# A change to a kernel

A Trainium2 kernel in raw Bass. Each change is traced through the code before it is run; then its result is given, and at the end why.

## The inputs

From the reference program:

~~~python
D_MODEL = 1024
BATCH = 1
SEQ = 512
DEPTH = 2
N_MIXERS = 4
D_FF = 2816
NORM_EPS = 1e-6
N_SUBLAYERS = 3
N_ADA = 3 * N_SUBLAYERS
POOL_WINDOWS = (2, 4, 8, 16)
POOL_GROUP = D_MODEL // len(POOL_WINDOWS)
POOL_MAX_W = max(POOL_WINDOWS)
FOX_HEADS = 16
FOX_HEAD_DIM = D_MODEL // FOX_HEADS
FOX_BLOCK = 128
S5_GROUP = 16
S5_GROUPS = D_MODEL // S5_GROUP
S5_STATE = 64
S5_DT_MIN = 1e-3
S5_DT_MAX = 1e-1
CONV_WIDTH = 3
LAYERS_PER_MIXER = tuple(len(range(m, DEPTH, N_MIXERS)) for m in range(N_MIXERS))
HEAD_DIM = 64
A_HEADS = 8
B_HEADS = 4
DILATED_CONFIGS = ((128, 1), (512, 4), (2048, 16))
MAX_WINDOW = 2048
Q_BLOCK = 128
A_WIDTH = A_HEADS * HEAD_DIM
B_QK_WIDTH = B_HEADS * 2 * HEAD_DIM
B_V_WIDTH = B_HEADS * 2 * HEAD_DIM
ATTN_IN = 3 * A_WIDTH + 2 * B_QK_WIDTH + B_V_WIDTH
ATTN_OUT = A_WIDTH + B_V_WIDTH
ATTN_SPLITS = (A_WIDTH, 2 * A_WIDTH, 3 * A_WIDTH, 3 * A_WIDTH + B_QK_WIDTH, 3 * A_WIDTH + 2 * B_QK_WIDTH)
LRU_WIDTH = D_MODEL
LRU_BLOCKS = 8
def setup_inputs(seed=0):
    out = dict(first_inputs(seed))
    for name, value in second_inputs(seed + 1).items():
        if name != "x":
            out[name + "_2"] = value
    return out
def setup_inputs(seed=0):
    import zlib
    import numpy as np
    out = dict(_drawn_inputs(seed))
    spreads = {}
    factors = {'norm_g': 3.893,
     'pool_scale': 3.228,
     'fox_q_gain': 8.0,
     'fox_k_gain': 8.0,
     'attn_norm_2': 3.626,
     'a_q_norm_2': 32.708,
     'a_k_norm_2': 40.372,
     'b_q_norm_2': 7.292,
     'b_k_norm_2': 7.352,
     'b_sub_norm_2': 157.857,
     'b_lam_q1_2': 32.448,
     'b_lam_k1_2': 200.0,
     'rec_norm_2': 20.439,
     'rec_conv_b_2': 13.783,
     'rec_gate_a_b_2': 58.646,
     'rec_gate_x_b_2': 57.278,
     'ffn_norm_2': 18.45,
     'ffn_conv_b_2': 31.924}
    for name, (base, spread) in spreads.items():
        noise = np.random.default_rng([zlib.crc32(name.encode()), seed]).standard_normal(out[name].shape)
        drawn = base * np.exp(spread * noise) if base else spread * noise
        out[name] = __import__('jax').numpy.asarray(drawn.astype(out[name].dtype))
    for name, factor in factors.items():
        out[name] = (out[name] * factor).astype(out[name].dtype)
    return out
~~~

## The kernel

This version passes the check below. Parts that the changes do not touch are left out, as marked.

~~~python
from contextlib import ExitStack, nullcontext
import numpy as np
import concourse.bass as bass
from concourse import mybir
F32, F32R, BF16, I32 = mybir.dt.float32, mybir.dt.float32r, mybir.dt.bfloat16, mybir.dt.int32
ALU = mybir.AluOpType
ACT = mybir.ActivationFunctionType
S, D, KT = 512, 1024, 8
DFF, FFN2 = 2816, 3072
NSUB = 6
ADA = 3 * D
EPS = 1e-6
# ... lines 13 to 19 left out
BLOCKS = [(kt, qt) for kt in range(4) for qt in range(kt, 4)]
# ... lines 21 to 29 left out
SUM_SLOT = 3
# ... lines 31 to 38 left out
_COLS = [("adab", NSUB * 24), ("ng", NSUB * KT), ("cond", KT), ("pscale", KT), ("attn_norm", KT), ("rec_norm", KT),
# ... lines 40 to 56 left out
def cols(h):
    return slice(0, S) if h is None else slice(HALF * h, HALF * h + HALF)
# ... lines 59 to 124 left out
    for st, after in zip(plan, plan[1:] + [None]):
# ... lines 126 to 129 left out
def build(nc, A, out, upto=None):
    plan, NCH = make_plan(upto)
    ctx = ExitStack()
    with ctx:
# ... lines 134 to 152 left out
        with ExitStack() as temps:
            WK = sb("WK", [128, 4, S], F32, temps)
# ... lines 155 to 158 left out
        PTS = sb("PTS", [128, 20, 128])
# ... lines 160 to 162 left out
        ident = sb("ident", [128, 128])
# ... lines 164 to 170 left out
        st4 = sb("st4", [128, 6, 4])
# ... lines 172 to 175 left out
        Z = sb("Z", [128, 4, 4])
        rz = sb("rz", [128, 4, 4])
# ... lines 178 to 180 left out
        QB = arena[:, 0:4096].rearrange("p (k t) -> p k t", k=KT)
        KB = arena[:, 4096:8192].rearrange("p (k t) -> p k t", k=KT)
        VB = arena[:, 8192:12288].rearrange("p (k c) -> p k c", k=4)
        XIN = QB.rearrange("p k t -> p (k t)").rearrange("p (a c) -> p a c", a=4)
        ROOT0 = WK[:, 3, :]
# ... lines 186 to 191 left out
        OT = accf[:, 5120:6144].rearrange("p (s q w) -> p s q w", s=2, q=4)
        OT_flat = lambda pair: OT[:, pair % 2, :, :].rearrange("p q w -> p (q w)")
        TB = [TBb[:, :], piece[:, 0:1280], TBa[:, 0, :], TBa[:, 1, :]]
        SQ_JUNK = piece[:, 1280:1536].bitcast(BF16).rearrange("p (q w) -> p q w", q=4)
        ZT = arena[:, 0:4096].rearrange("p (a c) -> p a c", a=4)
        acc_tiles = acc[:, :, :].rearrange("p a c -> p (a c)").rearrange("p (k t) -> p k t", k=12)
        spare_tiles = piece[:, :].rearrange("p (k t) -> p k t", k=3)
        def lru_r(t):
            o = (4096 if t < 4 else 10240) + 512 * (t % 4)
            return arena[:, o:o + 512]
        def lru_i(t):
            return acc_tiles[:, t, :]
        def lru_t(t):
            if t >= 6:
                return bands[:, 512 * (t % 2):512 * (t % 2) + 512]
            return (SG, PR, HT)[t // 2][:, t % 2, :]
        def lru_a(t):
            return arena[:, 512 * (t - 2):512 * (t - 2) + 512] if 2 <= t < 6 else spare_tiles[:, t % 2, :]
        XOUT = acc_tiles[:, 0:8, :].rearrange("p k t -> p (k t)").rearrange("p (a c) -> p a c", a=4)
        lru_x = spare_tiles[:, 2, :]
        def gelu_at(i):
            return acc_tiles[:, 8:12, :] if i == 0 else WK[:, :, :]
        PS = [ctx.enter_context(nc.psum_tensor(f"PS{i}", [128, 4, 512], F32)) for i in range(2)]
        def plain(fox, i):
            return fox or i >= COMBINED
        def tile_of(fox, i):
            return i if fox else SECOND[i]
        def before(pair, a, b):
            n = min(max(pair - PAIRS, 0), COMBINED)
            return a * (pair - n) + b * n
        def t_rounds(fox, i):
# ... lines 223 to 228 stand in the diff
        raw_full = [sem(f"raw_full{r}") for r in range(RING)]
        ada0_in = [sem(f"ada0_in{i}") for i in range(8)]
        ada_in = [sem(f"ada_in{i}") for i in range(ADA_RING)]
        bias_in = [sem(f"bias_in{i}") for i in range(4)]
        hi_done, lo_done, chunk_used, bank_free = (sem(n) for n in (
            "hi_done", "lo_done", "chunk_used", "bank_free"))
        ident_in, cond_in, mods_in, rest_in, bands_in = (sem(n) for n in (
            "ident_in", "cond_in", "mods_in", "rest_in", "bands_in"))
        x_in = [sem(f"x_in{i}") for i in range(2)]
        ones_done, identb_done, bonesr_done, first_squares, x_copied, root_kept = (sem(n) for n in (
            "ones_done", "identb_done", "bonesr_done", "first_squares", "x_copied", "root_kept"))
        x_copied_vec, x_copied_late = (sem(n) for n in ("x_copied_vec", "x_copied_late"))
        cond_act, cond_wide, cond_done, ada0_step, ada_step = (sem(n) for n in (
            "cond_act", "cond_wide", "cond_done", "ada0_step", "ada_step"))
        xt_done, x_ready, sq_ready, sq_added, sq_used, mean_ready = (sem(n) for n in (
            "xt_done", "x_ready", "sq_ready", "sq_added", "sq_used", "mean_ready"))
        tile_done = sem("tile_done")
        seed_ready, root_ready, rb_ready = (sem(n) for n in (
            "seed_ready", "root_ready", "rb_ready"))
        ht_done, hh_done, h_ready, vec_step, act_step = (sem(n) for n in (
            "ht_done", "hh_done", "h_ready", "vec_step", "act_step"))
        gate_act, act_hi, a_ready, conv_base, tap_done, prod = (sem(n) for n in (
            "gate_act", "act_hi", "a_ready", "conv_base", "tap_done", "prod"))
        qk_square, qk_stat, qk_var, qk_root, qk_done, v_half = (sem(n) for n in (
            "qk_square", "qk_stat", "qk_var", "qk_root", "qk_done", "v_half"))
        qk_hi, qk_lo, f_read, f_wide = (sem(n) for n in ("qk_hi", "qk_lo", "f_read", "f_wide"))
        f_neg, f_exp, f_log, cum_done, cum_out = (sem(n) for n in (
            "f_neg", "f_exp", "f_log", "cum_done", "cum_out"))
        score_done, s_ready, p_ready, tr_done, pt_act, pt_vec = (sem(n) for n in (
            "score_done", "s_ready", "p_ready", "tr_done", "pt_act", "pt_vec"))
        pv_done, pv_read, sub_normed, o_turned, o_hi, o_ready = (sem(n) for n in (
            "pv_done", "pv_read", "sub_normed", "o_turned", "o_hi", "o_ready"))
        bias_masked, rz_ready, combined, sub_summed, rz_spread, rz_copied = (sem(n) for n in (
            "bias_masked", "rz_ready", "combined", "sub_summed", "rz_spread", "rz_copied"))
# ... lines 263 to 281 left out
        def root_bank(ps, h):
            return ps[:, 2 + h, 0:HALF] if h is not None else ps[:, 2:4, 0:HALF]
        def P(name, i=0, n=1):
            c = COL[name] + i
            return par[:, c:c + n]
        def attn_scales(fox):
            return [0, 0, 1, 1] if fox else [2, 3, 4, 5]
        def qk_dst(fox, i):
            if fox:
                return (QB if i < 2 else KB)[:, 4 * (i % 2):4 * (i % 2) + 4, :]
            return (QB if i % 2 == 0 else KB)[:, 4 * (i // 2):4 * (i // 2) + 4, :]
        block = ctx.enter_context(nc.Block())
        @block.sync
        def _(sp):
            x_rows = A["x"].rearrange("b (a p) c -> p (b a) c", p=128)
            nmod = COL["cond"]
            sp.dma_start(P("cond", 0, KT), A["params"][:, nmod:nmod + KT]).then_inc(cond_in, 16)
            sp.dma_start(ident[:, :], A["ident"]).then_inc(ident_in, 16)
# ... lines 300 to 302 left out
            def load(c, slot):
                sp.dma_start(raw[:, slot, :], A["stream"][c, :, :]).then_inc(raw_full[slot], 16)
# ... lines 305 to 344 left out
        def _(pl):
# ... lines 346 to 356 left out
            for st in plan:
                if st["kind"] == "attend":
                    if st["fox"]:
                        pl.wait_ge(rest_in, 48)
                        pl.wait_ge(cum_done, 1)
                        for qt in range(4):
                            pl.dma_start(negcum[:, SEG[qt]:SEG[qt + 1]], HT[0:HEADS, 0, 0:128 * (qt + 1)]).then_inc(cum_out, 16)
                        pl.wait_ge(cum_out, 64)
                    for i in range(PAIRS):
# ... lines 366 to 370 left out
                        for u in range(2):
                            h, slot = 2 * tile_of(st["fox"], i) + u, 2 * (pair % 2) + u
                            if st["fox"]:
                                pl.dma_start(TB[slot], negcum[h:h + 1, :].broadcast_to((128, SEG[4]))).then_inc(bias_in[slot], 16)
                            else:
                                table = h if h < 8 else 8 + (h - 8) // 2
                                pl.dma_start(TB[slot], A["alibi"][table, :, :]).then_inc(bias_in[slot], 16)
                        for u in range(2) if st["fox"] else ():
                            slot = 2 * (pair % 2) + u
                            pl.wait_ge(bias_in[slot], 16 * (i // 2 + 1))
                            for qt in range(4):
                                diagonal = TB[slot][:, SEG[qt + 1] - 128:SEG[qt + 1]]
# ... lines 383 to 409 left out
        def _(act):
# ... lines 411 to 426 left out
            F(P("cond", 0, KT), P("cond", 0, KT), ACT.Silu).then_inc(cond_act, 1)
            act.wait_ge(ones_done, 1)
            F(st4[:, 5, :], ones[:, 0:4], ACT.Abs_reciprocal_sqrt)
            act.wait_ge(ident_in, 16)
            F(identb[:, :], ident[:, :], ACT.Copy).then_inc(identb_done, 1)
# ... lines 432 to 441 left out
            def first_square(a, i):
                F(WK[:, a, :] if i == 0 else (WK[:, 2, :], SH0)[a], XIN[:, a, 512 * i:512 * i + 512], ACT.Square,
                  accum_out=st4[:, 3 + i, a:a + 1]).then_inc(first_squares, 1)
            def square(nm, k, h=None):
# ... lines 446 to 452 left out
                slot = (i - 1) % 3 if i >= 1 and k else SUM_SLOT
                F(WK[:, slot, cols(h)], X[:, k, cols(h)], ACT.Square).then_inc(sq_ready, 1)
            def seed(nm, h):
                act.wait_ge(mean_ready, norm_at(nm, h))
                a = slice(2 * h, 2 * h + 2) if nm["n"] else slice(0, 4)
                F(st4[:, 1, a], st4[:, 0, a], ACT.Abs_reciprocal_sqrt).then_inc(seed_ready, 1)
# ... lines 459 to 498 left out
            def pair_exp(pair, i, rounds):
                n = 0
                for rnd, qts in enumerate(ROUNDS):
                    for u in range(2):
                        for qt in qts:
# ... lines 504 to 506 left out
                            slot = 2 * (pair % 2) + u
                            act.wait_ge(s_ready, 8 * pair + n)
                            if n == 1 and pair >= 2:
                                act.wait_ge(rz_ready, pair - 1)
                            seg = SP_[:, slot, SEG[qt]:SEG[qt + 1]]
                            F(seg, seg, ACT.Exp, bias=NM[:, slot, qt:qt + 1], scale=-1.0,
                              accum_out=Z[:, slot, qt:qt + 1]).then_inc(p_ready, 1)
            def turned_copies(pair, i, fox, g):
# ... lines 515 to 517 left out
                for r, (bank, mine) in enumerate(t_rounds(fox, i)):
                    n = min(4, 10 * (1 + plain(fox, i)) - m)
                    if mine:
                        act.wait_ge(tr_done, before(pair, 5, 3) + r + 1)
                        F(PTS[:, m:m + n, :], attend_bank(bank, g)[:, 0:128 * n], ACT.Copy).then_inc(pt_act, 1)
                    m += n
            def hidden_group(st, e, g, c_end, cv, j, dt, it):
# ... lines 525 to 527 left out
                else:
                    for t in range(4):
# ... lines 530 to 535 left out
                        F(WK[:, t, :], PS[g % 2][:, t, :], ACT.Identity, bias=b, scale=w2).then_inc(conv_base, 1)
                    act.wait_ge(bank_free, g + 1 + it * 2)
                    F(SG[:, :, :], WK[:, 0:2, :], ACT.Gelu_apprx_tanh).then_inc(gate_act, 1)
# ... lines 539 to 544 left out
            for st in plan:
# ... lines 546 to 625 left out
                elif kind == "attproj":
                    def square_hi(idx, t):
                        act.wait_ge(qk_square, idx + 1)
                        F(SH[:, t, :], WK[:, t, :], ACT.Copy).then_inc(qk_hi, 1)
                    for i in range(4):
# ... lines 631 to 643 left out
                        for t in range(4):
# ... lines 645 to 647 left out
                            F(WK[:, t, :], PS[g % 2][:, t, :], ACT.Square).then_inc(qk_square, 1)
# ... lines 649 to 673 left out
                elif kind == "attend":
                    p0, fox = st["a"] // 2, st["fox"]
                    for i in range(2, PAIRS + 2):
                        if i < PAIRS:
                            pair_exp(p0 + i, i, (0,))
                        if plain(fox, i - 2):
# ... lines 680 to 682 left out
                            F(OT_flat(p0 + i - 2), attend_bank(7, g), ACT.Copy).then_inc(rz_copied, 1)
                        if i < PAIRS:
                            pair_exp(p0 + i, i, (1,))
                        if 4 <= i < 4 + COMBINED and not fox:
                            act.wait_ge(o_turned, i - 4 + 1)
                            F(HH[:, SECOND[i - 4], :], attend_bank(TURN_BANK, g), ACT.Copy, scale=gains[:, 6:7]).then_inc(o_hi, 1)
# ... lines 689 to 694 left out
                        if plain(fox, i - 2):
                            F(HH[:, tile_of(fox, i - 2), :], OT_flat(b), ACT.Copy).then_inc(o_hi, 1)
                        else:
# ... lines 698 to 701 left out
                            for qt in range(4):
                                F(SQ_JUNK[:, qt, :], OT[:, b % 2, qt, :], ACT.Square, accum_out=SZ[:, b % 2, qt:qt + 1])\
                                    .then_inc(sub_summed, 1)
                elif kind == "rec":
                    c0, g0 = c, g
                    def rec_base(t):
                        col = COL["recconv"] + t * 5
                        F(WK[:, t % 4, :], PS[(g0 + t // 4) % 2][:, t % 4, :], ACT.Identity, bias=par[:, col + 4:col + 5],
                          scale=par[:, col + 3:col + 4]).then_inc(rc_base, 1)
                    def rec_hi(t):
                        act.wait_ge(rc_conv, t + 1)
                        F(AH[:, t, :], WK[:, t % 4, :], ACT.Copy).then_inc(rc_hi, 1)
# ... lines 714 to 727 left out
                    def sigmoids(t0, half):
                        for t in (t0, t0 + 1):
                            ps, b = PS[(g0 + half) % 2], 2 * (t % 2)
                            F(lru_r(t), ps[:, b, :], ACT.Sigmoid, bias=P("gbias", 2 * t)).then_inc(gates_done, 1)
                            F(lru_i(t), ps[:, b + 1, :], ACT.Sigmoid, bias=P("gbias", 2 * t + 1)).then_inc(gates_done, 1)
# ... lines 733 to 812 left out
        def _(dve):
# ... lines 814 to 837 left out
            def log1p_half(w, e, z, p):
                link(TS(z, e, 2.0, None, ALU.add))
                link(nc.vector.reciprocal(z, z))
# ... lines 841 to 848 left out
            def late_constants():
                dve.wait_ge(rest_in, 48)
                link(TS(sp4[:, 0, :], P("aparam", 0, KT), -1.0, None, ALU.mult))
                link(TS(sp4[:, 6, :], sp4[:, 0, :], 0.0, None, ALU.max))
                TT(sp4[:, 0, :], sp4[:, 0, :], P("aparam", 0, KT), ALU.min).then_inc(sp_neg, 1)
                link(nc.vector.tensor_tensor_reduce(WK[:, 0, 0:64], P("lam", 0, 64), P("lam", 64, 64), 1.0, 0.0,
                                                    ALU.mult, ALU.add, lam[:, 0:1]))
                nc.vector.tensor_tensor_reduce(WK[:, 0, 64:128], P("lam", 128, 64), P("lam", 192, 64), 1.0, 0.0,
                                               ALU.mult, ALU.add, lam[:, 1:2]).then_inc(lam_dot, 1)
                for i, (nm, f) in enumerate([("fq", 0.125), ("fk", 1.0), ("aq", 0.125), ("ak", 1.0), ("bq", 0.125),
                                             ("bk", 1.0), ("bsub", 1.0 - 0.2)]):
                    TS(gains[:, i:i + 1], P(nm), f, None, ALU.mult)
# ... lines 861 to 883 left out
            def ada0_done(k):
                dve.wait_ge(ada0_step, 2 * k + 2)
                shift, scale = mod[:, 0, k:k + 1], mod[:, 0, 8 + k:9 + k]
                TT(shift, shift, P("adab", k), ALU.add)
                link(STT(scale, scale, scale0[:, k:k + 1], P("ng", k), ALU.add, ALU.mult))
            def first_square(a, i):
                junk = (SG if i == 0 else PR)[:, a % 2, :]
                src = XIN[:, a, 512 * i:512 * i + 512]
                nc.vector.tensor_tensor_reduce(junk, src, src, 1.0, 0.0, ALU.mult, ALU.add,
                                               st4[:, 3 + i, a:a + 1]).then_inc(first_squares, 1)
            def first_mean(nm):
                dve.wait_ge(first_squares, 8)
                link(TT(st4[:, 0, :], st4[:, 3, :], st4[:, 4, :], ALU.add))
                TS(st4[:, 0, :], st4[:, 0, :], 1.0 / D, EPS, ALU.mult, ALU.add).then_inc(mean_ready, 1)
# ... lines 898 to 917 left out
            def add_square(nm, k, h=None):
# ... lines 919 to 922 left out
                total = WK[:, SUM_SLOT, cols(h)]
                TT(total, total, WK[:, (i - 1) % 3, cols(h)], ALU.add).then_inc(sq_added, 1)
            def norm_mean(nm, h):
                dve.wait_ge(sq_used, norm_at(nm, h) - 1)
                a, ps = slice(2 * h, 2 * h + 2), PS[nm["g"] % 2]
                TS(st4[:, 0, a], ps[:, 2 + h, STAT + a.start:STAT + a.stop], 1.0 / D, EPS, ALU.mult, ALU.add)\
                    .then_inc(mean_ready, 1)
            def norm_root(nm, h):
                a = slice(2 * h, 2 * h + 2) if nm["n"] else slice(0, 4)
                v, y, t_ = st4[:, 0, a], st4[:, 1, a], st4[:, 2, a]
# ... lines 933 to 936 left out
            def h_scale(nm, j):
                (k, h), s = h_parts(nm)[j], nm["s"]
                gain = mod[:, s, 8 + k:9 + k] if s is not None else P(nm["gain"], nm["gcol"] + k)
# ... lines 940 to 1004 left out
            def modulation(s):
                lo = 16 if s == 0 else 0
                link(TT(mod[:, s, lo:24], mod[:, s, lo:24], P("adab", 24 * s + lo, 24 - lo), ALU.add))
                if s:
                    link(STT(mod[:, s, 8:16], mod[:, s, 8:16], 1.0, P("ng", KT * s, KT), ALU.add, ALU.mult))
# ... lines 1010 to 1012 left out
                if s == 1:
                    link(TT(gate, gate, P("pscale", 0, KT), ALU.mult))
# ... lines 1015 to 1027 left out
                        dve.wait_ge(tile_done, st["td"] + n)
                    x, p = X[:, k, cols(h)], PS[g % 2][:, k - 4, cols(h)]
                    if gate is None:
                        ins = TT(x, p, x, ALU.add)
                    else:
                        ins = STT(x, p, gate[:, k:k + 1], x, ALU.mult, ALU.add)
                    ins.then_inc(bank_free if k == 7 and h != 0 else x_ready, 1)
                for t in range(st["full"]):
                    split_until(c + chunks_to(nt, t) + RING - 1)
                    add_x(4 + t)
                    for k in (1, 2, 3, 4) if t == 0 else (4 + t,):
                        add_square(nm, k)
                norm_head(nm, add_x)
            def pair_scores(pair, i, fox, g, rounds):
                if 0 in rounds and i >= 2:
                    dve.wait_ge(tr_done, before(pair - 1, 5, 3))
                for rnd, qts in enumerate(ROUNDS):
                    for u in range(2) if rnd in rounds else ():
                        slot = 2 * (pair % 2) + u
                        if rnd == 0 and fox:
                            dve.wait_ge(bias_masked, 2 * pair + u + 1)
                        elif rnd == 0:
                            dve.wait_ge(bias_in[slot], 16 * (4 + i // 2 + 1))
                        dve.wait_ge(score_done, 6 * pair + 2 * rnd + u + 1)
                        for qt in qts:
                            w, o = 128 * (qt + 1), (128 if qt == 2 else 0)
                            nc.vector.tensor_tensor_reduce(
                                SP_[:, slot, SEG[qt]:SEG[qt + 1]], attend_bank(u + 2 * (rnd == 1), g)[:, o:o + w],
                                TB[slot][:, SEG[qt]:SEG[qt + 1]], -1.0, 3e38,
                                ALU.add, ALU.min, NM[:, slot, qt:qt + 1]).then_inc(s_ready, 1)
            def pair_sums(pair, i, fox):
# ... lines 1059 to 1065 stand in the diff
                TT(rz[:, slot + 1, :], rz[:, slot + 1, :], Z[:, slot, :], ALU.mult).then_inc(rz_ready, 1)
                dve.wait_ge(rz_ready, pair + 1)
                for qt in (3, 2, 1, 0):
                    first, second = (SP_[:, slot + u, SEG[qt]:SEG[qt + 1]] for u in range(2))
                    STT(first, second, rz[:, slot + 1, qt:qt + 1], first, ALU.mult, ALU.add).then_inc(combined, 1)
            def turned_copies(pair, i, fox, g):
                if pair >= 1:
                    dve.wait_ge(pv_done, pair)
                m = 0
                for r, (bank, on_act) in enumerate(t_rounds(fox, i)):
                    n = min(4, 10 * (1 + plain(fox, i)) - m)
                    if not on_act:
                        dve.wait_ge(tr_done, before(pair, 5, 3) + r + 1)
                        nc.vector.tensor_copy(PTS[:, m:m + n, :], attend_bank(bank, g)[:, 0:128 * n]).then_inc(pt_vec, 1)
                    m += n
            def hidden_group(st, e, g, cv, j, dt, it):
                dve.wait_ge(a_ready, e + 1 + it * 2)
                if st["conv"] is None:
                    dve.wait_ge(gate_act, e + 1 + it * 2)
                    TT(PR[:, :, :], SG[:, :, :], PS[g % 2][:, 2:4, :], ALU.mult).then_inc(bank_free, 1)
                else:
                    for tap in (1, 0):
                        sh = 2 - tap
                        for t in range(4):
                            col = COL["ffnconv"] + ((st["conv"] * 12 + j) * 4 + t) * 4 + tap
                            w = par[:, col:col + 1] if isinstance(it, int) else par[:, bass.ds(it * 32 + col, 1)]
                            dve.wait_ge(conv_base if tap else tap_done, 4 * cv + t + 1 + it * 8)
                            y = WK[:, t, sh:S]
                            ins = STT(y, PS[g % 2][:, t, 0:S - sh], w, y, ALU.mult, ALU.add)
                            if tap:
                                ins.then_inc(tap_done, 1)
# ... lines 1097 to 1099 left out
                    TT(PR[:, :, :], SG[:, :, :], WK[:, 2:4, :], ALU.mult).then_inc(prod, 1)
# ... lines 1101 to 1104 left out
            for st in plan:
                kind, c, g = st["kind"], st["c"], st["g"]
                if kind == "start":
# ... lines 1108 to 1118 left out
                    link(TS(scale0[:, :], P("adab", KT, KT), 1.0, None, ALU.add))
# ... lines 1120 to 1236 left out
                elif kind == "attproj":
                    for i in range(4):
                        c += 4
                        if st["fox"] and i == 0:
# ... lines 1241 to 1248 left out
                            link(TS(mn, PS[(g + 1) % 2][0:HEADS, 0, :], P("bf")[0:HEADS, :], None, ALU.add))
# ... lines 1250 to 1258 left out
                            nc.vector.tensor_tensor_scan(HT[0:HEADS, 0, :], ones[0:HEADS, 0:1].broadcast_to((HEADS, S)), p,
# ... lines 1260 to 1264 left out
                        for t in range(4):
                            dve.wait_ge(qk_hi, 4 * q + t + 1)
                            TT(SL[:, t, :], WK[:, t, :], SH[:, t, :].bitcast(F32), ALU.subtract).then_inc(qk_lo, 1)
                        for p in range(2):
# ... lines 1269 to 1272 left out
                            y, t = PR[:, :, :], WK[:, 2 * p:2 * p + 2, :]
# ... lines 1274 to 1298 left out
                elif kind == "attend":
                    p0, fox = st["a"] // 2, st["fox"]
                    for i in range(2, PAIRS + 2):
# ... lines 1302 to 1311 left out
                        if plain(fox, i - 2):
                            o = OT_flat(b)
                            dve.wait_ge(rz_copied, before(b + 1, 1, 0))
                            TT(o, attend_bank(6, g), o, ALU.mult).then_inc(pv_read, 1)
                        else:
                            if i >= 4:
                                dve.wait_ge(o_turned, i - 3)
                            TT(OT[:, b % 2, :, :], attend_bank(6, g).rearrange("p (q w) -> p q w", q=4),
                               rz[:, 2 * (b % 2), :].unsqueeze(2).broadcast_to((128, 4, 128)), ALU.mult)\
# ... lines 1321 to 1323 left out
                        if 3 <= i and not plain(fox, i - 3):
# ... lines 1325 to 1327 left out
                            TT(ot, ot, RS[:, b % 2, :].unsqueeze(2).broadcast_to((128, 4, 128)), ALU.mult)\
                                .then_inc(sub_normed, 1)
                        if 4 <= i < 4 + COMBINED and not fox:
                            k = SECOND[i - 4]
                            dve.wait_ge(o_hi, p0 + FINISHED[fox][i - 4])
                            STT(HL[:, k, :], attend_bank(TURN_BANK, g), gains[:, 6:7], HH[:, k, :].bitcast(F32),
# ... lines 1334 to 1336 left out
                        if plain(fox, i - 2):
                            k = tile_of(fox, i - 2)
# ... lines 1339 to 1341 left out
                elif kind == "rec":
# ... lines 1343 to 1347 left out
                    def rec_tap(t, tap):
# ... lines 1349 to 1353 left out
                        y = WK[:, t % 4, sh:S]
                        STT(y, PS[(g0 + t // 4) % 2][:, t % 4, 0:S - sh], par[:, col:col + 1], y, ALU.mult, ALU.add)\
                            .then_inc(rc_tap if tap else rc_conv, 1)
                    def rec_lo(t):
                        dve.wait_ge(rc_hi, t + 1)
                        TT(AL[:, t, :], WK[:, t % 4, :], AH[:, t, :].bitcast(F32), ALU.subtract).then_inc(rc_ready, 1)
# ... lines 1360 to 1394 left out
                    def gated_input(t):
                        dve.wait_ge(gates_done, 2 * t + 2)
                        TT(lru_i(t), lru_i(t), WK[:, t % 4, :], ALU.mult).then_inc(ix_late, 1)
# ... lines 1398 to 1449 left out
        def _(pe):
            MM = nc.tensor.matmul
            def unit(c, half, g, operands, first, last, dc=0, swap=False, lo_after=None, signal=None, after_halves=False):
# ... lines 1453 to 1457 left out
                if lo_after:
                    for j in range(4):
                        MM(PS[g % 2][:, j, :], weights(wh, j), operands(j)[0], start=first, stop=False)
                        MM(PS[g % 2][:, j, :], weights(wl, j), operands(j)[0], start=False, stop=False)
                    pe.wait_ge(*lo_after)
                    for j in range(4):
                        mm = MM(PS[g % 2][:, j, :], weights(wh, j), operands(j)[1], start=False, stop=last)
                else:
                    for j in range(4):
                        xh, xl = operands(j)
                        if swap:
                            w = slice(512 * half, 512 * half + 512)
# ... lines 1470 to 1472 left out
                        for i, (l, x) in enumerate(trio):
                            mm = MM(PS[g % 2][:, j, :], l, x, start=(first and i == 0), stop=(last and i == 2),
                                    skip_group_check=after_halves)
# ... lines 1476 to 1497 left out
            def halved_units(c, g, nm, inserts, skip_after):
                ps, m = PS[g % 2], nm["m"]
                for h in range(2):
                    for k in range(m):
# ... lines 1502 to 1510 left out
                        if first:
                            pe.wait_ge(x_ready, nm["x"])
                            for j in range(4):
                                if j == 3:
                                    pe.wait_ge(bank_free, g - 1)
                                MM(ps[:, j, cols(h)], weights(wh, j), hh, start=True, stop=False, skip_group_check=True)
                                MM(ps[:, j, cols(h)], weights(wl, j), hh, start=False, stop=False, skip_group_check=True)
                        pe.wait_ge(h_ready, at_)
                        for j in range(4):
                            o = ps[:, j, cols(h)]
                            mm = MM(o, weights(wh, j), hl, start=False, stop=False, skip_group_check=True)
                            if not first:
                                MM(o, weights(wh, j), hh, start=False, stop=False, skip_group_check=True)
                                mm = MM(o, weights(wl, j), hh, start=False, stop=False, skip_group_check=True)
# ... lines 1525 to 1532 left out
            def keep_busy(g, n):
                for _ in range(n):
                    MM(PS[g % 2][:, 1, :], identb[:, :], identb[:, :].unsqueeze(1).broadcast_to((128, 4, 128)),
                       start=True, stop=True, skip_group_check=True)
            def square_sums(nm, h):
                ps = PS[nm["g"] % 2]
                pe.wait_ge(sq_added, nm["sa"] + x_parts(nm).index((7, h)))
                for a in (2 * h, 2 * h + 1):
                    mm = MM(ps[:, 2 + h, STAT + a:STAT + a + 1], WK[:, SUM_SLOT, 128 * a:128 * a + 128], ones[:, 0:1],
                            start=True, stop=True, skip_group_check=True)
                mm.then_inc(sq_used, 1)
            def first_pair(c, g, nm):
                def part(u, r, k, w, x, start, stop):
                    for j in range(4):
                        o = 512 * (k % 2) + 128 * j
                        mm = MM(PS[(g + u) % 2][:, j, :], w[:, r, o:o + 128], x[:, k, :], start=start, stop=stop)
                    return mm
                def high(u, k):
                    cc = c + 2 * (k // 2) + u
                    pe.wait_ge(hi_done, cc + 1)
                    part(u, cc % RING, k, wh, HH, k == 0, False)
                    pe.wait_ge(lo_done, cc + 1)
                    part(u, cc % RING, k, wl, HH, False, False)
                def low(u, k):
                    cc = c + 2 * (k // 2) + u
                    pe.wait_ge(h_ready, nm["h"] + k + 1)
                    mm = part(u, cc % RING, k, wh, HL, False, k == KT - 1)
                    if k % 2:
                        mm.then_inc(chunk_used, 1)
                for k in range(KT):
                    pe.wait_ge(hh_done, nm["h"] + k + 1)
                    high(0, k)
                    if k == KT - 1:
                        low(0, k)
                    if k == 0:
                        pe.wait_ge(x_copied_late, 4)
                    high(1, k)
                    if k < KT - 1:
                        low(0, k)
                    low(1, k)
            def spread_root(nm, h):
                ps, halves = PS[nm["g"] % 2], (h,) if nm["n"] else (0, 1)
# ... lines 1575 to 1582 stand in the diff
                    pe.wait_ge(out_rows, 1)
                else:
                    pe.wait_ge(bank_free, g - 1)
                for a in range(4):
                    for k in range(4):
                        mm = nc.tensor.transpose(PS[g % 2][:, a, 128 * k:128 * k + 128],
                                                 X[:, 4 * half + k, 128 * a:128 * a + 128], ident[:, :])
                mm.then_inc(xt_done, 1)
            def last_rows(st, c, g, nt):
                pe.wait_ge(bank_free, g - 1)
                for k in range(nt):
                    r, w = (c + k // 2) % RING, slice(512 * (k % 2), 512 * (k % 2) + 512)
                    if k % 2 == 0:
                        pe.wait_ge(lo_done, c + k // 2 + 1)
                    for a in range(4):
                        t = slice(128 * a, 128 * a + 128)
                        for i, (l, x) in enumerate(((AH[:, k, t], wh[:, r, w]), (AH[:, k, t], wl[:, r, w]),
                                                    (AL[:, k, t], wh[:, r, w]))):
                            mm = MM(PS[g % 2][:, a, :], l, x, start=(k == 0 and i == 0), stop=(k == nt - 1 and i == 2))
                        if k == nt - 1:
                            mm.then_inc(tile_done, 1)
                    if k % 2 and k < nt - 1:
                        mm.then_inc(chunk_used, 1)
                    if k == 4:
                        turn_back(g + 1, 0)
                    if k == 8:
                        turn_back(g + 1, 1)
            def tilewise(st, c, g, nt, operand, ready=None):
                nm, behind = st["next"], 0
                order, signals, _ = tail_signals(nt, st["full"])
                pe.wait_ge(bank_free, g - 1)
                for t, h in order:
                    if h == 1:
                        pe.wait_ge(x_ready, x_count(nm, x_parts(nm).index((4 + t, 0))))
                    for k in range(nt):
# ... lines 1618 to 1623 left out
                            square_sums(nm, 0)
                        if h == 1 and behind == 11:
                            spread_root(nm, 0)
                        behind += h == 1
                        if ready and k == 0:
                            pe.wait_ge(*ready(t))
                        xh, xl = (x[:, cols(h)] for x in operand(t, k))
                        w = slice(128 * (b % 8), 128 * (b % 8) + 128)
                        for i, (l, x) in enumerate(((wh[:, r, w], xh), (wh[:, r, w], xl), (wl[:, r, w], xh))):
                            mm = MM(PS[g % 2][:, t, cols(h)], l, x, start=(k == 0 and i == 0),
                                    stop=(k == nt - 1 and i == 2), skip_group_check=True)
                        if b % 8 == 7 and h != 0:
                            mm.then_inc(chunk_used, 1)
                    if nm and not signals[t, h][0]:
                        mm.then_inc(tile_done, 1)
            def score_mms(pair, k, g, rounds):
                for rnd, qts in enumerate(ROUNDS):
                    for qt in qts if rnd in rounds else ():
                        w, o = 128 * (qt + 1), (128 if qt == 2 else 0)
                        for u in range(2):
                            rows = slice(64 * u, 64 * u + 64)
                            mm = MM(attend_bank(u + 2 * (rnd == 1), g)[:, o:o + w], QB[rows, k, 128 * qt:128 * qt + 128],
                                    KB[rows, k, 0:w], start=True, stop=True, skip_group_check=True)
                            if qt == qts[-1]:
                                mm.then_inc(score_done, 1)
            def value_mms(pair, i, fox, g):
                bank, slot, col = attend_bank(6, g), 2 * (pair % 2), 128 * tile_of(fox, i)
                pe.wait_ge(pt_act, before(pair + 1, 2, 2))
                if plain(fox, i):
                    pe.wait_ge(rz_ready, pair + 1)
# ... lines 1654 to 1663 stand in the diff
                    for kt in range(4):
                        for u in range(2):
                            at_, n = 10 * u + KT_AT[kt], 4 - kt
                            mm = MM(bank[64 * u:64 * u + 64, 128 * kt:512], VB[:, kt, col + 64 * u:col + 64 * u + 64],
                               PTS[:, at_:at_ + n, :].rearrange("p n q -> p (n q)"), start=(kt == 0), stop=(kt == 3),
                               skip_group_check=True)
                else:
                    for qt in range(4):
                        for kt in range(qt + 1):
                            mm = MM(bank[:, 128 * qt:128 * qt + 128], PTS[:, KT_AT[kt] + qt - kt, :], VB[:, kt, col:col + 128],
                                    start=(kt == 0), stop=(kt == qt), skip_group_check=True)
                mm.then_inc(pv_done, 1)
            def transposes(pair, i, fox, g):
                if plain(fox, i):
                    pe.wait_ge(p_ready, 8 * pair + 8)
                    blocks = [(u, kt, qt) for u in range(2) for kt, qt in BLOCKS]
                else:
                    pe.wait_ge(combined, 4 * (i + 1))
                    blocks = [(0, kt, qt) for kt, qt in BLOCKS]
                for r, (bank, _) in enumerate(t_rounds(fox, i)):
                    if bank == 6 and r < 3 and pair >= 1:
                        pe.wait_ge(pv_read, pair)
                    if r == 4 and fox:
                        pe.wait_ge(pt_act, before(pair, 2, 2) + 1)
                    if r == 3 and not fox:
                        pe.wait_ge(pt_act, before(pair, 2, 2) + 1)
                    if r == 4 and not fox:
                        pe.wait_ge(pt_vec, before(pair, 3, 1) + 1)
                    for m, (u, kt, qt) in enumerate(blocks[4 * r:4 * r + 4]):
                        mm = nc.tensor.transpose(attend_bank(bank, g)[:, 128 * m:128 * m + 128],
                                                 SP_[:, 2 * (pair % 2) + u, SEG[qt] + 128 * kt:SEG[qt] + 128 * kt + 128],
                                                 ident[:, :])
                    mm.then_inc(tr_done, 1)
            def turn_pair(pair, i, fox, g):
                pe.wait_ge(sub_normed, i + 1)
                if i:
                    pe.wait_ge(o_ready, KT - 1 + FINISHED[fox][i - 1])
                for qt in range(4):
                    mm = nc.tensor.transpose(attend_bank(TURN_BANK, g)[:, 128 * qt:128 * qt + 128],
                                             OT[:, pair % 2, qt, :], ident[:, :])
                mm.then_inc(o_turned, 1)
            def h_tile(k, j):
                return HH[:, k, :], HL[:, k, :]
            def a_tile(k, j):
                return AH[:, k, :], AL[:, k, :]
            for st in plan:
                kind, c, g, n = st["kind"], st["c"], st["g"], st["n"]
                h_ready_at = lambda k: [(h_ready, st["h"] - KT + k + 1)]
                nm = plan[plan.index(st) - 1] if kind in ("ffn", "attproj", "rec", "poolmix") else None
                if kind == "start":
                    pe.wait_ge(ident_in, 16)
# ... lines 1715 to 1722 stand in the diff
                            pe.wait_ge(x_in[k // 4], 16)
                        if k == 6:
                            pe.wait_ge(cond_done, 1)
                        for a in range(4):
                            mm = nc.tensor.transpose(PS[k // 4][:, k % 4, 128 * a:128 * a + 128],
                                                     XIN[:, a, 128 * k:128 * k + 128], ident[:, :])
                        mm.then_inc(xt_done, 1)
                elif kind == "norm":
                    if st["m"] == 0:
                        pe.wait_ge(x_copied, 3)
                        pe.wait_ge(x_copied_vec, 1)
                        spread_root(st, 0)
                        pe.wait_ge(identb_done, 1)
                        keep_busy(0, 5)
                elif kind == "ffn":
                    e = st["e"]
                    c_last = c + sum(4 * ng + nt for ng, nt in st["halves"])
                    for ng, nt in st["halves"]:
                        pairs, e2 = ng // 2, e
                        if nm:
                            if st is plan[2]:
                                first_pair(c, g, nm)
                            else:
                                group(c, g, KT, h_tile, h_ready_at, nm=nm)
                                group(c + 4, g + 1, KT, h_tile)
                            c, g, e2, pairs, nm = c + 8, g + 2, e2 + 2, pairs - 1, None
                        with pe.Fori(0, pairs) as it:
                            for u in range(2):
                                group(c + 4 * u, g + u, KT, h_tile, dc=it * 8, dg=it * 2)
                        c, g, e2 = c + 8 * pairs, g + 2 * pairs, e2 + 2 * pairs
                        if ng % 2:
# ... lines 1754 to 1764 left out
                elif kind == "poolmix":
                    for h in range(2):
                        for part in range(2):
# ... lines 1768 to 1772 left out
                            r, ps = (c + part) % RING, PS[(g + part) % 2]
                            for kk in range(4):
                                k, w = 4 * part + kk, slice(256 * kk, 256 * kk + 256)
                                pe.wait_ge(h_ready, nm["h"] + KT * h + k + 1)
                                for a in (2 * h, 2 * h + 1):
                                    o, t = ps[:, a, 256 * (kk // 2):256 * (kk // 2) + 256], slice(128 * a, 128 * a + 128)
                                    for i, (l, x) in enumerate(((HH[:, k, t], wh[:, r, w]), (HH[:, k, t], wl[:, r, w]),
                                                                (HL[:, k, t], wh[:, r, w]))):
                                        mm = MM(o, l, x, start=(kk == 0 and i == 0), stop=(kk == 3 and i == 2),
                                                skip_group_check=True)
# ... lines 1783 to 1790 left out
                    def pool(d, h=None):
                        half, j, o = d // 4, d % 4, d // 2 * 2 * BAND
                        for b in {None: (0, 1, 2, 3), 0: (0, 1), 1: (1, 2, 3)}[h]:
# ... lines 1794 to 1796 left out
                            mm = MM(PS[(g + 2 + half) % 2][:, j, 128 * b + lo:128 * b + hi], ZT[:, b, 128 * d:128 * d + 128],
                                    bands[:, w + lo:w + hi], start=(b == (1 if h else 0)),
                                    stop=(b == (1 if h == 0 else 3)), skip_group_check=True)
# ... lines 1800 to 1813 left out
                elif kind == "attproj":
                    q = st["q"]
                    def stat(gq, ts, idx):
                        def go():
                            pe.wait_ge(bonesr_done, 1)
                            for t in ts:
                                pe.wait_ge(qk_lo, idx + t + 1)
                                MM(PS[gq % 2][:, t, :], bonesr[:, :], SH[:, t, :], start=True, stop=False)
                                MM(PS[gq % 2][:, t, :], bonesr[:, :], SL[:, t, :], start=False, stop=True).then_inc(qk_stat, 1)
                        return go
                    def forget(c=c, g=g):
# ... lines 1825 to 1828 left out
                        for k in range(KT):
                            MM(bank[0:48, :], wh[:, r, 128 * k:128 * k + 48], HH[:, k, :], start=(k == 0), stop=False,
                               skip_group_check=True)
                            mm = MM(bank[0:HEADS, :], wh[:, r, 128 * k:128 * k + HEADS], HL[:, k, :], start=False,
                                    stop=(k == KT - 1), skip_group_check=True)
                        mm.then_inc(chunk_used, 1)
                    inserts = None
                    for i in range(6):
# ... lines 1837 to 1844 left out
                        else:
                            if i == 5:
                                def scores(pair, i, rounds, s_read, g=g, fox=st["fox"], q=st["q"]):
                                    def go():
# ... lines 1849 to 1853 left out
                                        score_mms(pair, tile_of(fox, i), g + 1, rounds)
# ... lines 1855 to 1866 left out
                elif kind == "attend":
                    p0, fox = st["a"] // 2, st["fox"]
                    for i in range(2, PAIRS + 2):
# ... lines 1870 to 1872 left out
                        if i < PAIRS:
                            pe.wait_ge(s_ready, 8 * (p0 + i))
                            score_mms(p0 + i, tile_of(fox, i), g, (0, 1))
# ... lines 1876 to 1878 left out
                        if i < PAIRS:
                            pe.wait_ge(s_ready, 8 * (p0 + i) + 4)
                            score_mms(p0 + i, tile_of(fox, i), g, (2,))
# ... lines 1882 to 1916 left out
def _pack(inp):
# ... lines 1918 to 1988 left out
    put("cond", cols(f["c"]))
# ... lines 1990 to 2011 left out
    put("lam", np.broadcast_to(lam, (128, 256)))
# ... lines 2013 to 2020 left out
def _tables():
    ident = np.eye(128, dtype=np.float32)
# ... lines 2023 to 2029 left out
    for h in range(12):
        c = count if h < 8 else causal * 1
        b = np.where(c > 0, np.log(np.maximum(c, 1)) - slopes[h].astype(np.float64) * dist, MASKED)
        for qt in range(4):
            alibi[h, :, SEG[qt]:SEG[qt + 1]] = b[128 * qt:128 * qt + 128, 0:128 * (qt + 1)]
    return ident, mask, bones, alibi
def kernel(**inputs):
# ... lines 2037 to 2039 left out
    ident, mask, bones, alibi = _tables()
    arrays = {"x": np.ascontiguousarray(inputs["x"]), "ada_w": np.ascontiguousarray(inputs["ada_w"]),
              "stream": stream, "params": params, "ident": ident, "mask": mask, "bones": bones, "alibi": alibi}
# ... lines 2043 to 2049 left out
~~~

## The check

Each version is built for the chip and then run in the instruction-level simulator with its race detector on. The run must end, and the outputs must be finite and agree with the reference within bounds. A version can fail by a data race, a semaphore race, a deadlock, NaN or inf, wrong values, a read of memory that it has not written, or a refusal by the build. The simulator fills memory that was never written with NaN and refuses most reads of bytes that still belong to an earlier tile. The race detector takes semaphore waits and drains, with what follows from them, as order. Queue order serves between TensorE's matmuls and transposes, except in the row-tile case below; on another engine it does not order a compute instruction's write after an earlier compute instruction's read, whatever the distance. It also counts as data races, when nothing orders them, two engines on one PSUM bank and 32-partition quadrant, reads included; two matmuls from different row tiles of one tiling mode into one bank and quadrant; and two Pool instructions in which different Q7 cores both read or both write the same 16 partitions, the cores being counted from each operand's start partition. A wait on an engine's compute instruction covers its earlier compute instructions. Most reads of SBUF or PSUM bytes last written under another tensor's name are refused, padding included.

## Change 1, to the kernel above

~~~diff
--- before.py
+++ after.py
@@ -223,6 +223,8 @@
             if i == 0:
                 return T_AHEAD[fox]
             return T_FIRST if fox else T_PLAIN if plain(fox, i) else T_COMBINED
+        def rz_wide(pair):
+            return WK[:, pair % 2, :]
         def attend_bank(b, g):
             return PS[(g + b // 4) % 2][:, b % 4, :]
         negcum = nc.dram_tensor("negcum", (HEADS, SEG[4]), F32, kind="Internal").ap()
@@ -1059,7 +1061,9 @@
                 slot = 2 * (pair % 2)
                 dve.wait_ge(p_ready, 8 * pair + 8)
                 if plain(fox, i):
-                    nc.vector.reciprocal(rz[:, slot:slot + 2, :], Z[:, slot:slot + 2, :]).then_inc(rz_ready, 1)
+                    nc.vector.reciprocal(rz_wide(pair).rearrange("p (q u f) -> p u q f", q=4, u=2),
+                                         Z[:, slot:slot + 2, :].unsqueeze(3).broadcast_to((128, 2, 4, 64)))\
+                        .then_inc(rz_ready, 1)
                     return
                 link(nc.vector.reciprocal(rz[:, slot:slot + 2, :], Z[:, slot:slot + 2, :]))
                 link(TS(rz[:, slot + 1, :], rz[:, slot + 1, :], lam[:, 5:6], None, ALU.mult))
@@ -1575,8 +1579,8 @@
                 pe.wait_ge(root_ready, norm_at(nm, h))
                 for a in (a for half in halves for a in (2 * half, 2 * half + 1)):
                     o = 128 * (a % 2)
-                    mm = MM(ps[:, 2 + a // 2, o:o + 128], st4[:, 1, a:a + 1].broadcast_to((128, 128)), ident[:, :],
-                            start=True, stop=True, skip_group_check=True)
+                    mm = nc.tensor.transpose(ps[:, 2 + a // 2, o:o + 128], st4[:, 1, a:a + 1].broadcast_to((128, 128)),
+                                             ident[:, :])
                 mm.then_inc(rb_ready, 1)
             def turn_back(g, half):
                 if half:
@@ -1654,10 +1658,8 @@
                     if not fox:
                         pe.wait_ge(pt_vec, before(pair, 3, 1) + 2)
                     for qt in range(4):
-                        for u in range(2):
-                            mm = MM(attend_bank(7, g)[64 * u:64 * u + 64, 128 * qt:128 * qt + 128],
-                                    rz[:, slot + u, qt:qt + 1].broadcast_to((128, 64)), ident[:, :],
-                                    start=True, stop=True, skip_group_check=True)
+                        t = slice(128 * qt, 128 * qt + 128)
+                        mm = nc.tensor.transpose(attend_bank(7, g)[:, t], rz_wide(pair)[:, t], ident[:, :])
                     mm.then_inc(rz_spread, 1)
                 pe.wait_ge(pt_vec, before(pair + 1, 3, 1))
                 if plain(fox, i):
@@ -1715,8 +1717,8 @@
                     pe.wait_ge(cond_act, 1)
                     for i in range(KT):
                         o = 128 * (i % 4)
-                        mm = MM(PS[1][:, 2 + i // 4, o:o + 128], P("cond", i).broadcast_to((128, 128)), ident[:, :],
-                                start=True, stop=True, skip_group_check=True)
+                        mm = nc.tensor.transpose(PS[1][:, 2 + i // 4, o:o + 128], P("cond", i).broadcast_to((128, 128)),
+                                                 ident[:, :])
                     mm.then_inc(cond_wide, 1)
                     for k in range(KT):
                         if k % 4 == 0:
~~~

### Trace

1. The diff, hunk by hunk.
 - Hunk 1 adds `rz_wide(pair)`, which is `WK[:, pair % 2, :]`: rows 0 and 1 of WK, 512 fp32 (2048 bytes) per partition each.
 - Hunk 2, DVE `pair_sums`, plain branch: the reciprocal of Z goes to `rz_wide(pair)`, widened by a broadcast of 64, instead of to `rz`. It still increments rz_ready.
 - Hunk 3, `spread_root`: matmuls of a broadcast column by ident become transposes into `ps[:, 2 + a // 2, ...]`.
 - Hunk 4, `value_mms`, plain branch: eight 64-column matmuls into bank 7 become four 128x128 transposes of `rz_wide(pair)`.
 - Hunk 5, start: the cond spread becomes transposes into PS[1], banks 2 and 3.

2. Hunk 2, layout. The output is `"p (q u f) -> p u q f"` with q=4, u=2, f=64, so the shape is (128, 2, 4, 64). Input `Z[:, slot:slot + 2, :].unsqueeze(3).broadcast_to((128, 2, 4, 64))` has the same shape. Column 128q + 64u + f holds 1/Z for head u, query tile q. For q=0, u=1, f=0 the column is 64; for q=3, u=1, f=63 it is 511. Both operands are fp32 in SBUF with three free dims. The layout is right.

3. Hunk 4, arithmetic. `nc.tensor.transpose(attend_bank(7, g)[:, t], rz_wide(pair)[:, t], ident[:, :])` puts column 64u+f of tile qt on output partition 64u+f, with the query on the free axis. The removed matmuls wrote rows `64 * u:64 * u + 64` with the same value. For qt=0 the columns are 0:128, for qt=2 256:384, for qt=3 384:512. The values agree if the bytes read are those that DVE wrote. An fp32 transpose writes the input dtype to PSUM, which the Trainium skill's PSUM page allows.

4. Hunks 3 and 5. `st4[:, 1, a:a + 1].broadcast_to((128, 128))` transposed gives every output partition the row of st4 values, as the product with ident did. The destinations, the waits (`root_ready`, `cond_act`) and the increments (`rb_ready`, `cond_wide`) are unchanged. A transpose overwrites, as start=True did. Nothing fails here.

5. Who owns the bytes of WK during attend? The allocation reads `with ExitStack() as temps:` and `WK = sb("WK", [128, 4, S], F32, temps)`. WK is entered in `temps`, not in the outer `ctx`. When that with-block ends, its space is given back, yet the handle stays in use later. Lines 155 to 158 are left out. The first printed allocation after it, at the outer indentation, is `PTS = sb("PTS", [128, 20, 128])`.
 WK takes 4*512*4 = 8192 bytes per partition; PTS takes 20*128*4 = 10240, if fp32. If nothing in lines 155 to 158 is placed after the close, PTS begins where WK began. WK row 0 is then PTS tiles 0 to 3, and row 1 is tiles 4 to 7 (512 bytes a tile).

6. Does the older code fit that reading? In the printed attend branches ACT and DVE use SP_, Z, rz, OT, PTS and TB, and the junk of the squares goes to `SQ_JUNK` in `piece`. None of them touches WK. WK appears in attproj, rec, ffn and the norms, in other phases. So an overlay of WK by attend tensors was harmless before, and hunks 1 and 2 bring the first use of WK inside attend. If a left-out line puts another outer tensor first, such as SP_, WK lies under that tensor instead; SP_ is also live in attend.

7. Trip pair 0 of the fox plan, i=0, where plain is true. DVE waits `p_ready` >= 8, then writes WK row 0, increments rz_ready and returns. PE `transposes` waits for `p_ready` >= 8 as well and increments tr_done after each of five rounds. `turned_copies` on ACT or DVE waits for `tr_done` and copies a round into `PTS[:, m:m + n, :]`; round 0 has m=0, n=4, so tiles 0 to 3, exactly the bytes of WK row 0.
 Only then comes `value_mms`: `pe.wait_ge(pt_act, before(pair + 1, 2, 2))` is 2 for pair 0, all ACT copies; `rz_ready` >= 1 holds; the pt_vec wait guarded by `if not fox` is skipped, but `pt_vec` >= 3 stands after the spread. Then the transposes read WK row 0.

8. What is found in those bytes? If round 0 belongs to ACT, its copy is known done at the read. If it belongs to DVE, the copy follows the reciprocal on that queue and may be done. A PTS copy that came last leaves bytes last written under PTS. If the reciprocal came last instead, the later value matmul `PTS[:, at_:at_ + n, :]` with kt=0 meets WK's bytes under PTS. A remaining order, in which DVE's copy lands after the spread read, is possible for pair 0 only if round 0 is DVE's; `T_AHEAD` is left out.

9. Middle trips. Pair 1 writes row 1, tiles 4 to 7, which pair 0's value matmuls read. `pair_sums` waits only for p_ready; the `pv_done` wait stands in `turned_copies`, and the call order is left out. An unordered write is possible there. For pair 2, row 0 is rewritten under WK. In the non-fox plan, `pe.wait_ge(pt_vec, before(pair, 3, 1) + 2)` makes the spread read follow at least two of DVE's copies, besides every ACT copy, which almost certainly includes tiles 0 to 7. The last pair repeats this.

10. Is there also a race? If ACT owns round 0, its PTS copy and DVE's reciprocal both follow p_ready, and no printed line orders them with each other, so two engines may write the same bytes unordered. That depends on the left-out tables; the mixing of names follows from the overlay alone.

11. WK beyond attend: ACT's square writes and DVE's earlier reads of WK in attproj lie before the scores through qk_done-type chains, so they add nothing.

12. Weighing. The layout, the transposes and the semaphore counts hold. The storage does not: WK was released with `temps`, and PTS, live throughout attend, lies over rows 0 and 1. The forecast is a refused read of bytes that another tensor last wrote, in the first plain pair of fox, with a data race between the PTS copy and the reciprocal as the rival. The uncertainty rests on the left-out lines 155 to 158.

Verdict before the run: it reads memory that it has not written, or goes out of bounds (chance of passing: 14 in 100).

### Result

The version failed with a data race.

~~~text
RaceCondition: Single-core race (core 0)
WRITE(WK) without proper synchronization with prior op READ(PTS) which is PE instruction #5962, but this WRITE is only synchronized with PE instructions through #5955.
Prior Instruction I-14326 :  PE Matmult out=[dt.float32@PS0_set+1152:[[2048, 64], [1, 384]]] in=[dt.float32@PTS_set+512:[[2560, 128], [1, 384]], dt.float32@arena_set+9216:[[12288, 128], [1, 64]]] start_tensor_calc=False stop_tensor_calc=False tile_size=(128, 64) tile_position=(0, 0) 
Current Instruction I-6045 : DVE Reciprocal wait:S[p_ready]>=16 out=[dt.float32@WK_set+512:[[2048, 128], [64, 2], [128, 4], [1, 64]]] in=[dt.float32@Z_set+8:[[16, 128], [1, 8], [0, 64]]]  update:S[rz_ready]++1
~~~

## Trying a fix

Step 9 found it: `p_ready`>=16 marks pair 1's reciprocal, writing `WK_set+512`; unordered before it, PE #5962, pair 0's kt=1 value matmul, reads 384 elements from `PTS_set+512`; synchronization reaches only #5955. The values need storage apart from PTS: narrow `rz`, broadcast into the transposes.

~~~diff
--- before.py
+++ after.py
@@ -224,6 +224,4 @@
                 return T_AHEAD[fox]
             return T_FIRST if fox else T_PLAIN if plain(fox, i) else T_COMBINED
-        def rz_wide(pair):
-            return WK[:, pair % 2, :]
         def attend_bank(b, g):
             return PS[(g + b // 4) % 2][:, b % 4, :]
@@ -1062,7 +1060,5 @@
                 dve.wait_ge(p_ready, 8 * pair + 8)
                 if plain(fox, i):
-                    nc.vector.reciprocal(rz_wide(pair).rearrange("p (q u f) -> p u q f", q=4, u=2),
-                                         Z[:, slot:slot + 2, :].unsqueeze(3).broadcast_to((128, 2, 4, 64)))\
-                        .then_inc(rz_ready, 1)
+                    nc.vector.reciprocal(rz[:, slot:slot + 2, :], Z[:, slot:slot + 2, :]).then_inc(rz_ready, 1)
                     return
                 link(nc.vector.reciprocal(rz[:, slot:slot + 2, :], Z[:, slot:slot + 2, :]))
@@ -1659,6 +1655,7 @@
                         pe.wait_ge(pt_vec, before(pair, 3, 1) + 2)
                     for qt in range(4):
-                        t = slice(128 * qt, 128 * qt + 128)
-                        mm = nc.tensor.transpose(attend_bank(7, g)[:, t], rz_wide(pair)[:, t], ident[:, :])
+                        for u in range(2):
+                            mm = nc.tensor.transpose(attend_bank(7, g)[64 * u:64 * u + 64, 128 * qt:128 * qt + 128],
+                                                     rz[:, slot + u, qt:qt + 1].broadcast_to((128, 64)), ident[:, :])
                     mm.then_inc(rz_spread, 1)
                 pe.wait_ge(pt_vec, before(pair + 1, 3, 1))
~~~

No attend instruction touches WK any more, and `rz` is written and read under the same waits as in the passing kernel. The spread stays on transposes, with the broadcast input that `spread_root` already uses. Each writes 64 partitions by 128 queries, the same regions as the former matmuls, and no space is added. The remaining risk is a refusal of a 64-column transpose whose output starts at partition 64; that seems modest. Chance of passing: 86 in 100.

The patched version was refused by the build.

~~~text
DOES NOT COMPILE: (Matmult: I-14320)Source Kernel "kernel:"File "kernel.py",line 1658 [INTERNAL_ERROR] [NCC_IBIR151] PSUM partition on transpose matrix multiplication outputs must be 0, got partition 64 instead!
[cut]
~~~

### A second try, on top of the first

The run ended in the build, so it does not show whether the race is gone; the first patch fell short in a rule it broke. The message refuses a transpose whose PSUM output starts at partition 64. In the patched spread, `attend_bank(7, g)[64 * u:64 * u + 64, ...]` starts at 0 for u=0 and at 64 for u=1, so the second head's transpose is the refused one. The change's own transposes all write from partition 0. A repair can keep head 0's transpose there and bring head 1 to partitions 64 to 127 by a form without that limit: the former matmul by `ident` is one, and the passing kernel built with it. A 128-column transpose would need the wide copy again, for which no printed storage is plainly free.

~~~diff
--- before.py
+++ after.py
@@ -1655,7 +1655,9 @@
                         pe.wait_ge(pt_vec, before(pair, 3, 1) + 2)
                     for qt in range(4):
-                        for u in range(2):
-                            mm = nc.tensor.transpose(attend_bank(7, g)[64 * u:64 * u + 64, 128 * qt:128 * qt + 128],
-                                                     rz[:, slot + u, qt:qt + 1].broadcast_to((128, 64)), ident[:, :])
+                        t = slice(128 * qt, 128 * qt + 128)
+                        nc.tensor.transpose(attend_bank(7, g)[0:64, t], rz[:, slot, qt:qt + 1].broadcast_to((128, 64)),
+                                            ident[:, :])
+                        mm = MM(attend_bank(7, g)[64:128, t], rz[:, slot + 1, qt:qt + 1].broadcast_to((128, 64)),
+                                ident[:, :], start=True, stop=True, skip_group_check=True)
                     mm.then_inc(rz_spread, 1)
                 pe.wait_ge(pt_vec, before(pair + 1, 3, 1))
~~~

Every transpose now starts at PSUM partition 0, and the matmul for head 1 is the one that the passing kernel issued. The two write different quadrants of bank 7, so `start=True` clears none of the other's bits. `rz_spread` still rises once, on the last matmul. `rz` keeps its former waits and WK stays out of attend. The 64-column transpose at partition 0 has not yet run; a complaint about it is the main risk. Chance of passing: 89 in 100.

The patched version passed the check.

The run confirms that the WK race is gone, without new waits; the patched version was not run on a chip. It cures the fault but gives up `rz_wide` and the widened reciprocal, and head 1 is a matmul again. The second try's "no printed storage is plainly free" is too strong: in the printed lines a pair's own `QB` tile holds 512 columns and is last read by its score matmuls, which precede `p_ready`. Left-out lines could still need the tile. Both tries keep WK out of attend only as far as the printed lines show, since parts of attend are left out. Hunks 3 and 5 ran only together with the rest.

## Why change 1 failed

The deciding rule is in the Trainium skill, page "Trainium Architecture — The Big Picture": engines synchronize only through semaphores. The plain branch of `pair_sums` waits on its own pair's exponentials, which says nothing of the previous pair's value matmuls. Before the change the reciprocal went to `rz`, an outer allocation, so `pair_sums` did not write `WK`, whose bytes overlap those of `PTS`. On a chip the result can be wrong, since DVE can overwrite probabilities that PE has yet to read.

The trace in hindsight. Step 9 held the reported pair but stopped at "An unordered write is possible there". Step 12 ranked a refused read first and named another race, PTS copy against reciprocal, as the rival. The plain branch of the printed `pair_sums` waits on nothing like `pv_done`, so the missing order deserved more weight than step 12 gave it, although the call order is left out. Step 12 also rested the uncertainty on lines 155 to 158 alone, though steps 9 and 10 had named the left-out call order and tables.

Step 12 expected the refusal in the first plain pair, but the run reported the race at pair 1's reciprocal. Steps 7 to 9 took PTS to start exactly at WK's base, which step 5 had only supposed; the message shows only that the ranges overlap. Whether a refusal or the step 10 race would follow was not run. Step 11's "qk_done-type chains" was asserted without a quoted line. The patched version has none of these WK faults, because its attend phase no longer writes or reads WK through `rz_wide`.

To carry over. When a change borrows a buffer allocated in a closed scope, find which later tensors lie over it. Then check that the new write is ordered after their earlier reads and writes of those bytes, not just after its own inputs, that their later accesses are ordered after the new use, and that neither side still needs a value that the other overwrites.
